# A change to a kernel

A Trainium2 kernel in raw Bass. Each change is traced through the code before it is run; then its result is given, and at the end why.

## The inputs

From the reference program:

~~~python
D_MODEL = 1024
BATCH = 1
SEQ = 256
DEPTH = 2
DEC_BATCH = 8
DEC_SEQ = 4
PAST_LEN = 1024
PAGE_SIZE = 128
HEAD_DIM = 64
N_HEADS_A = D_MODEL // (2 * HEAD_DIM)
N_HEADS_B = D_MODEL // (2 * HEAD_DIM)
W_A = N_HEADS_A * HEAD_DIM
W_B = N_HEADS_B * HEAD_DIM
MIX_WIDTH = W_A + W_B
SPLITS = (W_A, 2 * W_A, 3 * W_A, 3 * W_A + W_B, 3 * W_A + 2 * W_B)
DILATED_BRANCHES = ((128, 1), (512, 4), (2048, 16))
MAX_WINDOW = 2048
Q_BLOCK = 128
D_FF = 2816
N_EXPERTS = 8
TOP_K = 2
D_FF_EXPERT = 3584
N_DENSE = (DEPTH + 1) // 2
N_MOE = DEPTH // 2
DEEPNORM_ALPHA = (2 * DEPTH) ** 0.25
DEEPNORM_BETA = (8 * DEPTH) ** -0.25
SB_BIAS_INIT = -7.0
LN_EPS = 1e-5
RMS_EPS = 1e-6
kernel_name = 'hybrid_dilated_stickbreaking_decode_step'
~~~

The reference program's inputs, by name, type and shape:

~~~text
x_prompt: float32 [1, 256, 1024]
x_sample: float32 [8, 4, 1024]
cache_sb_k: float32 [2, 80, 128, 8, 64]
cache_sb_v: float32 [2, 80, 128, 8, 64]
cache_swa_k: float32 [2, 8, 1024, 8, 64]
cache_swa_v: float32 [2, 8, 1024, 8, 64]
page_table: int32 [8, 8]
w_in: float32 [2, 1024, 3072]
sb_bias: float32 [2, 8]
g_mix_a: float32 [2, 512]
g_mix_b: float32 [2, 512]
w_o: float32 [2, 1024, 1024]
ln_mix_g: float32 [2, 1024]
ln_mix_b: float32 [2, 1024]
ln_ffn_g: float32 [2, 1024]
ln_ffn_b: float32 [2, 1024]
w_gate: float32 [1, 1024, 2816]
w_up: float32 [1, 1024, 2816]
w_down: float32 [1, 2816, 1024]
w_router: float32 [1, 1024, 8]
we_gate: float32 [1, 8, 1024, 3584]
we_up: float32 [1, 8, 1024, 3584]
we_down: float32 [1, 8, 3584, 1024]
~~~

## The kernel

This version passes the check below. Parts that the changes do not touch are left out, as marked.

~~~python
from contextlib import ExitStack
import numpy as np
import concourse.bass as bass
from concourse import mybir
F32 = mybir.dt.float32
I32 = mybir.dt.int32
ALU = mybir.AluOpType
ACT = mybir.ActivationFunctionType
AX = mybir.AxisListType.X
P = 128
D = 1024
KD = D // P
SEQ, NS, DEC = 256, 8, 4
LAYERS = 2
HEADS, HD = 8, 64
HP = HEADS // 2
WID = HEADS * HD
PAST, PAGE = 1024, 128
PAGES = PAST // PAGE
SAMPLE = NS * DEC
ROWS = (P, P, SAMPLE)
T = len(ROWS)
TOK = SEQ + SAMPLE
FF, FFE, EXPERTS = 2816, 3584, 8
CH = 512
FPC = CH // P
SLOT = KD * CH
NSLOT = 7
# ... lines 29 to 36 stand in the diff
SPARSE = 512
SWA_TILES = 5
SWA_KEYS = SWA_TILES * P
KTILES = PAGES + SWA_TILES
GSEQ = P // SAMPLE
GROUPS = NS // GSEQ
SCALE = HD ** -0.5
ALPHA = (2 * LAYERS) ** 0.25
LN_EPS, RMS_EPS = 1e-5, 1e-6
BIG = 1e34
NEG = -1e30
BRANCHES = ((128, 1), (512, 4), (2048, 16))
def position_tables():
    def ln_count(dist):
        n = sum((dist % d == 0) & (dist <= w) for w, d in BRANCHES)
        return np.where((dist >= 0) & (n > 0), np.log(np.maximum(n, 1)), NEG)
    q, k = np.arange(P)[:, None], np.arange(P)[None, :]
    dist = np.concatenate([q - k, q - k + P, q - k], 1)
    slopes = 2.0 ** (-8.0 * np.arange(1, HEADS + 1) / HEADS)
    col = np.arange(SWA_KEYS)
    dense = SPARSE + (SWA_TILES - 1) * (col % P) + col // P
    s = col - (PAST - SPARSE)
    row = np.where(s < 0, dense, 16 * (s % 32) + s // 32)
    far = PAST + np.arange(DEC)[:, None] - row[None, :]
    past = -slopes[:, None, None] * far[None] + ln_count(far)[None]
    i, seq, owner, j = (a.reshape(s) for a, s in ((np.arange(DEC), (DEC, 1, 1, 1)), (np.arange(NS), (1, NS, 1, 1)),
                                                 (np.arange(NS), (1, 1, NS, 1)), (np.arange(DEC), (1, 1, 1, DEC))))
    own = np.where(seq == owner, ln_count(i - j), NEG)
    new_a = -slopes[:, None, None, None, None] * (i - j)[None] + own[None]
    new_b = np.broadcast_to(np.where((seq == owner) & (j < i), 0.0, NEG), new_a.shape)
    r = np.arange(P)
    head, of_group, query = 2 * (r // SAMPLE) + r % 8 // DEC, r % SAMPLE // 8, r % DEC
# ... lines 69 to 73 left out
    tabs = {
# ... lines 75 to 86 left out
        "block_pos": np.broadcast_to(np.array([pos for pos, _ in BLOCK_LIST])[None, :, None], (P, BLOCKS, EXPERTS)),
        "block_first": np.broadcast_to(np.array([BT * k for _, k in BLOCK_LIST])[None, :, None], (P, BLOCKS, EXPERTS)),
        "spill_number": np.broadcast_to(np.arange(SPILL)[None, :, None], (P, SPILL, EXPERTS)),
        "pos_number": np.broadcast_to(np.arange(EXPERTS)[None, :, None], (P, EXPERTS, EXPERTS)),
        "cap_number": np.broadcast_to(np.array(CAP)[None, :, None], (P, EXPERTS, EXPERTS)),
# ... lines 92 to 110 left out
DENSE_CHUNKS = [(c, min(FPC, FF // P - FPC * c)) for c in range(-(-FF // CH))]
DENSE_F = FF // P
DOWN_WHOLE = len(DENSE_CHUNKS) - 2
# ... lines 114 to 119 left out
SAMPLE_UNIT = PROJ_STEPS.index(("sample", None))
PROJ_COPIES = PROJ_UNITS + len(KV_CHUNKS) - 1
WO_UNITS = 2 * (T - 1) + 1
def last_use(c):
    return max([x + 1 for x, step in enumerate(PROJ_STEPS) if step[0] == c] + [SAMPLE_UNIT + 1] * (c in KV_CHUNKS))
# ... lines 125 to 136 left out
def attention_order():
    steps, turned = [], None
    for phase in range(4):
        g = phase % GROUPS
        for n in range(NU):
            if phase == 1 and n == NU - 3:
                steps += [("turn", 0, 0), ("turn", 0, 1)]
# ... lines 144 to 147 left out
            for kind in ("probs", "score"):
                heads = [h for h, at in enumerate(HEAD_PLACES[kind]) if at == (phase, n)]
# ... lines 150 to 153 left out
                steps.append(("weigh", phase - 1))
        if phase < 2:
            steps += [("new_keys", g), ("take_scores", g)]
        else:
            if phase == 2:
                steps += [("turn", 1, 0), ("turn", 1, 1)]
            steps.append(("select", g))
    return steps + [("sum", turned)]
ORDER = attention_order()
def before(kind, step):
    return sum(x[0] == kind for x in ORDER[:ORDER.index(step)])
HEAD_ORDER = [(1, h) for h in range(HEADS)] + [(0, h) for h in range(HEADS)]
UNITS_OF = {"key": 4, "probs": 1}
UNIT_AT, ATT_UNITS = {}, 0
for _step in ORDER:
    UNIT_AT[_step] = ATT_UNITS
    ATT_UNITS += 2 + _step[2] if _step[0] == "turn" else UNITS_OF.get(_step[0], 0)
TP_BANK = {}
for _step in ORDER:
    for _x in range(2 + _step[2] if _step[0] == "turn" else UNITS_OF.get(_step[0], 0)):
        _u = UNIT_AT[_step] + _x
        _k = sum(y[0] == "key" for y in ORDER[:ORDER.index(_step)])
        TP_BANK[_u] = (0, 1, 7)[(4 * _k + _x) % 3] if _step[0] == "key" else None
for _u in range(ATT_UNITS):
    if TP_BANK[_u] is None:
        TP_BANK[_u] = next(b for b in (0, 1) if b != TP_BANK.get(_u - 1))
SCORES = GROUPS * (NU + 1)
OUTS = 4 * GROUPS
LOADS_OF = [{"far": DEC, "near": 1, "half": PAGES // 2}[x[0]] for _ in range(GROUPS) for x in KEY_UNITS]
LOADS_OF += [PAGES // 2 if m else DEC if c == SWA_TILES - 1 else 1 for _ in range(GROUPS) for m, c in VALUE_UNITS]
def unit_landed(L, n):
# ... lines 185 to 191 stand in the diff
    return [c for c in (2 * p, 2 * p + 1) if c < MOE_CHUNKS]
def scattered(steps):
    out, ready, fresh = [], [], []
    for step in steps:
        out.append(step)
        if step[0] in ("G", "U", "D"):
            out += ready[:1]
            ready = ready[1:] + fresh
            fresh = []
        if step[0] == "D" and MOE_STEPS[step[1]][2] == STAGES - 1:
            fresh = [("scatter", step[2], t) for t in range(T)]
    return out + ready + fresh
# ... lines 204 to 225 stand in the diff
            steps.append(("G", at, b))
            if x == 0:
                steps += after_first[at]
        for x, b in enumerate(mine):
            steps.append(("U", at, b))
            if x:
                steps.append(("T", at, mine[x - 1]))
        steps += mid[at]
        for x, b in enumerate(mine):
            if x == max(0, len(mine) - 2):
                steps.append(("T", at, mine[-1]))
            steps.append(("D", at, b))
        steps += end[at]
    return scattered(steps)
MOE_ORDER = expert_order()
def numbered(kinds, sizes=None):
    at, n = {}, 0
    for step in MOE_ORDER:
        if step[0] in kinds:
            at[step] = n
            n += (sizes or {}).get(step[0], 1)
    return at, n
GU_AT, GU_ALL = numbered("GU")
G_AT, G_ALL = numbered("G")
D_AT, D_ALL = numbered("D")
PAIR_BANK = {"T": 1, "gather": 2, "turn": 1, "scatter": 2}
PB_AT, PB_ALL = numbered(PAIR_BANK, PAIR_BANK)
PB_ACT, PB_ACT_ALL = numbered(("T", "gather", "turn"), PAIR_BANK)
ADD_AT, ADD_ALL = numbered(("scatter",), PAIR_BANK)
PB_FREED = {}
# ... lines 256 to 262 stand in the diff
LOADS = [(at, what, c) for at, (_, _, p) in enumerate(MOE_STEPS) for what in "gud" for c in chunks_of(p)]
STEP_LOADS = 3 * MOE_CHUNKS
LOAD_AT = {x: n for n, x in enumerate(LOADS)}
SPILL_LOADS = [(p, what, c) for p in range(STAGES) for what in "gud" for c in chunks_of(p)]
def hybrid_decode_step(nc, ins, outs):
    y_p, y_s, sbk_p, sbv_p, sbk_s, sbv_s, swk_p, swv_p, swk_s, swv_s = outs
    ctx = ExitStack()
    with ctx:
        def sb(name, shape, dt=F32):
            return ctx.enter_context(nc.sbuf_tensor(name, shape, dt))
        def sem(name):
            return ctx.enter_context(nc.semaphore(name))
        ring = sb("ring", [P, NSLOT * SLOT])
        xT = sb("xT", [P, KD * TOK])
        x_tok = sb("x_tok", [P, T, D])
        kv_or_h = sb("kv_or_h", [P, DENSE_F * TOK])
        q_or_o = sb("q_or_o", [P, KD * TOK])
        k_or_ln = sb("k_or_ln", [P, KD * TOK])
        o_or_acc = sb("o_or_acc", [P, T, D])
        prompt_tab = sb("prompt_tab", [P, 3, 3 * P])
        past_bias = sb("past_bias", [P, SWA_KEYS])
        new_bias = sb("new_bias", [P, 2, GROUPS, SAMPLE])
        ident = sb("ident", [P, P])
        sb_probT = sb("sb_probT", [P, GSEQ, PAGES + 1, SAMPLE])
        swa_probT = sb("swa_probT", [P, GSEQ, SWA_TILES + 1, SAMPLE])
        own_head = sb("own_head", [P, HEADS])
        token_of = sb("token_of", [P, GROUPS, SAMPLE])
        g_mix = sb("g_mix", [P, LAYERS, KD])
        sb_bias = sb("sb_bias", [P, LAYERS, HEADS])
        row_head = sb("row_head", [P, HEADS])
        sb_bias_rows = sb("sb_bias_rows", [P, LAYERS])
        stats = sb("stats", [P, 2, 8])
# ... lines 295 to 300 left out
        def bank(b, n=1):
            return psum[:, b * CH:(b + n) * CH]
# ... lines 303 to 307 left out
        ln_gb = k_or_ln[:, 0:2 * D].rearrange("p (a d) -> p a d", a=2)
# ... lines 309 to 312 left out
        for L in range(LAYERS):
            half_slot, stage_slot, work_slot = (ring[:, x * SLOT:(x + 1) * SLOT] for x in WORK_SLOTS[L])
            places = [ring[:, x * SLOT + h * SLOT // 2:x * SLOT + (h + 1) * SLOT // 2]
# ... lines 316 to 321 left out
            att.append(dict(
                units=[x.rearrange("p (a b) -> p a b", b=WID) for x in places],
# ... lines 324 to 332 left out
        XG = FPC * 2 * BT
        xg = [kv_or_h[:, a * XG:(a + 1) * XG].rearrange("p (j h s) -> p j h s", j=FPC, h=2) for a in range(8)]
        hidT = [kv_or_h[:, (8 + a) * XG:(9 + a) * XG].rearrange("p (j h s) -> p j h s", j=FPC, h=2) for a in range(3)]
        pick = kv_or_h[:, 11 * XG:11 * XG + T * P].rearrange("p (t s) -> p t s", t=T)
# ... lines 337 to 339 left out
        y_sb = [q_or_o[:, 2 * CH:3 * CH], q_or_o[:, 3 * CH:4 * CH], extra[:, 0:CH]]
        probs_sb, probs_swa = (x[:, :, :, :].rearrange("p s a b -> p (s a b)") for x in (sb_probT, swa_probT))
        pickT = [x[:, a * TOK:(a + 1) * TOK] for x, n in ((probs_sb, 4), (probs_swa, 2), (past_bias, 2)) for a in range(n)]
# ... lines 343 to 390 left out
        pick_ready = sem("pick_ready")
        e_gu, e_exp, e_used, e_down = sem("expert_gate_up"), sem("expert_exp"), sem("expert_used"), sem("expert_down")
        pb_full, pb_act, y_copied, added = sem("pair_banks_full"), sem("pair_banks_copied"), sem("y_copied"), sem("scatter_added")
# ... lines 394 to 422 left out
        for L in range(LAYERS):
# ... lines 424 to 431 left out
            if L == 0:
                n = 0
                wg, wu = (ins[w][0].rearrange("(k p) f -> p k f", p=P) for w in ("w_gate", "w_up"))
                for c, m in DENSE_CHUNKS:
                    for b, w in enumerate((wg, wu)):
# ... lines 437 to 454 left out
        moe_end = [moe_base[s] + len(range(CYCLE[1].index(s), len(LOADS), NSLOT)) for s in range(NSLOT)]
        def spill_loaded(eng, p, what, c, i):
            n = SPILL_LOADS.index((p, what, c))
# ... lines 458 to 464 left out
        def projection_used(L, slot):
            c = PROJ_SLOTS[L].index(slot)
# ... lines 467 to 471 left out
        def load_pages(eng, L, dst, name, loaded, numbers):
            cache = ins[name][L].rearrange("b n h d -> b n (h d)")
            for j, page in enumerate(numbers):
# ... lines 475 to 498 left out
        def _(sp):
# ... lines 500 to 513 left out
            names = {key: n for n, (key, *_) in enumerate(stream)}
# ... lines 515 to 517 left out
            for a, name in enumerate(("distance", "ln_branches", "strict_mask")):
# ... lines 519 to 526 left out
            for L in range(LAYERS):
# ... lines 528 to 532 left out
                for n in range(2 * NU):
# ... lines 534 to 536 left out
                    if what[0] == "half":
                        first = PAGES * (GSEQ * g + what[1]) + PAGES // 2 * what[2]
                        numbers = page_numbers(sp, range(first, first + PAGES // 2)) if g else held[first:first + PAGES // 2]
# ... lines 540 to 569 left out
                for a, name in enumerate(("ln_mix_g", "ln_mix_b")):
                    sp.dma_start(ln_gb[:, a, :], ins[name][L].partition_broadcast(P)).then_inc(ln_in, 16)
                if L == 0:
                    first = names[L, "g", 0]
                    for n in range(first, names[L, "d", 0]):
                        load(n)
                    sp.wait_ge(ln_done, 2 * T * L + T)
                    for a, name in enumerate(("ln_ffn_g", "ln_ffn_b")):
# ... lines 578 to 580 left out
            def weights_of(what, c, e):
                if what == "d":
                    return wed[bass.ds(e, 1), :, FPC * c:FPC * (c + 1), :].rearrange("o p k f -> (o p) k f")
                return we["gu".index(what)][bass.ds(e, 1), :, :, c * CH:(c + 1) * CH].rearrange("o p k f -> (o p) k f")
            def expert_load(n, e):
                at, what, c = LOADS[n]
# ... lines 587 to 589 left out
                else:
                    before_at, before_what, _ = LOADS[n - NSLOT]
                    last = blocks_of(MOE_STEPS[before_at][1])[-1]
                    if before_what == "d":
                        sp.wait_ge(e_down, D_AT["D", before_at, last] + 1)
                    else:
                        sp.wait_ge(e_gu, GU_AT["GU"["gu".index(before_what)], before_at, last] + 1)
                sp.dma_start(slot_view(s, FPC if what == "d" else KD), weights_of(what, c, e)).then_inc(w_loaded[s], 16)
            def spill_load(n, e, i):
                p, what, c = SPILL_LOADS[n]
                s = ring_slot(n)
                if n >= NSLOT:
                    q, before_what, _ = SPILL_LOADS[n - NSLOT]
                    if before_what == "d":
                        sp.wait_ge(o_down, STAGES * i + (q + 1))
                    else:
                        sp.wait_ge(o_gu, 2 * STAGES * i + (2 * q + 1 + "gu".index(before_what)))
                sp.dma_start(slot_view(s, FPC if what == "d" else KD), weights_of(what, c, e)).then_inc(w_loaded[s], 16)
            sp.wait_ge(masked, 2 * HEADS * LAYERS)
            for dst, name in ((earlier, "earlier"), (ones, "ones"), (slot_number, "slot_number"),
                              (descending, "descending"), (is_token, "is_token"), (key_base, "key_base"),
                              (block_pos, "block_pos"), (block_first, "block_first"), (spill_number, "spill_number"),
                              (pos_number, "pos_number"), (cap_number, "cap_number"), (expert_number, "expert_number")):
                sp.dma_start(dst, ins[name]).then_inc(router_in, 16)
            sp.dma_start(w_router, ins["w_router"][0].rearrange("(k p) e -> p k e", p=P)).then_inc(router_in, 16)
            def planned(at):
                return sp.value_load(plan[0:1, at:at + 1] if isinstance(at, int) else plan[0:1, bass.ds(at, 1)],
                                     min_val=0, max_val=EXPERTS - 1)
            first = next(n for n, (at, _, _) in enumerate(LOADS) if at == 1)
            for n in range(first):
                expert_load(n, 0)
            sp.wait_ge(ln_done, 2 * T + T)
# ... lines 622 to 631 stand in the diff
            with sp.Fori(0, SPILL) as i:
                with sp.If(i < count):
                    e = planned(i + (1 + EXPERTS))
                    sp.wait_ge(o_added, 6 * i + 6)
                    for n in range(len(SPILL_LOADS)):
                        spill_load(n, e, i)
            for t, dst in enumerate((y_p[0, 0:P, :], y_p[0, P:SEQ, :], y_s.rearrange("b t d -> (b t) d"))):
                sp.wait_ge(ln_done, 2 * T * LAYERS - T + t + 1)
                sp.dma_start(dst, x_tok[0:ROWS[t], t, :]).then_inc(stored_y, 16)
            sp.wait_ge(stored_y, 16 * T)
        @block.gpsimd
        def _(pool):
            copies = [(src[L].rearrange("b n h d -> b (n h d)"), dst[L].rearrange("b n h d -> b (n h d)"), b)
                      for L in range(LAYERS)
                      for src, dst in ((ins["cache_swa_k"], swk_s), (ins["cache_swa_v"], swv_s)) for b in range(NS)]
            def shift(done, value):
                src, dst, b = copies.pop(0)
                n = (PAST - DEC) * WID
                pool.wait_ge(done, value)
                pool.dma_start(dst[b, 0:n].rearrange("(a c) -> a c", a=240),
                               src[b, DEC * WID:PAST * WID].rearrange("(a c) -> a c", a=240)).then_inc(shifted, 16)
            for L in range(LAYERS):
                pool.wait_ge(proj_free, PROJ_COPIES * (L + 1))
                if L == 0:
                    pool.wait_ge(tables_in, 16 * 11)
                for g, (prompt, sample) in enumerate(((swk_p, None), (swv_p, None), (sbk_p, sbk_s), (sbv_p, sbv_s))):
                    for t in range(2):
                        pool.dma_start(prompt[L, 0, t * P:(t + 1) * P].rearrange("t h d -> t (h d)"), kv[:, t, g, :])\
                            .then_inc(stored_kv, 16)
                    if sample is not None:
                        pool.dma_start(sample[L].rearrange("b t h d -> (b t) (h d)"), kv[0:SAMPLE, 2, g, :])\
                            .then_inc(stored_kv, 16)
                for w, out in enumerate((swk_s, swv_s)):
# ... lines 665 to 679 left out
        def _(pe):
# ... lines 681 to 686 left out
            def token_to_feature(u, src):
                for t, ready in enumerate(src):
# ... lines 689 to 697 left out
            for L in range(LAYERS):
                pe.wait_ge(tp_free, tp_at[L, "k"])
                for unit, (c, n) in enumerate(PROJ_STEPS, PROJ_UNITS * L):
# ... lines 701 to 733 left out
                def head_scores(n):
# ... lines 735 to 737 left out
                    bank6_free(n, before("sum", ("score", n)))
# ... lines 739 to 747 left out
                def head_sum(n):
                    m, h = HEAD_ORDER[n]
                    pe.wait_ge(tp_free, units + UNIT_AT["probs", n] + 1)
                    bank6_free(before("score", ("sum", n)), n)
# ... lines 752 to 794 left out
                def turn(g, m):
                    u = units + UNIT_AT["turn", g, m]
# ... lines 797 to 806 left out
                def value_unit(g, n):
                    m, c = VALUE_UNITS[n]
                    pT, tiles, vnew = (sb_probT, PAGES, kv[0:SAMPLE, 2, 3, :]) if m else (swa_probT, SWA_TILES, kv[0:SAMPLE, 2, 1, :])
                    if c == 0:
                        pe.wait_ge(tp_free, units + UNIT_AT["turn", g, m] + 2 + m)
# ... lines 812 to 834 left out
                for step in ORDER:
# ... lines 836 to 846 left out
                    elif step[0] == "turn":
                        turn(step[1], step[2])
# ... lines 849 to 857 left out
                for t in range(T - 1):
                    for c, w in enumerate(w_o):
# ... lines 860 to 863 left out
                for k in range(KD // 2):
                    for c, w in enumerate(w_o):
# ... lines 866 to 874 left out
                if L == 0:
                    for c, m in DENSE_CHUNKS:
                        wg, wu = arrived(pe, (L, "g", c)), arrived(pe, (L, "u", c))
                        for j in range(m):
# ... lines 879 to 881 left out
                            for a, w in enumerate((wg, wu)):
# ... lines 883 to 909 left out
                    rest = [(c, m, arrived(pe, (L, "d", c))) for c, m in DENSE_CHUNKS[DOWN_WHOLE:]]
                    for t in range(T):
                        for c, m, w in rest:
# ... lines 913 to 936 left out
            def gather_rows(b):
                for t in range(T):
                    for h in range(2):
                        last = pe.matmul(b[BT * h:BT * h + BT, :], pick[0:ROWS[t], t, 0:BT],
                                         x_tok[0:ROWS[t], t, h * CH:(h + 1) * CH], start=t == 0, stop=t == T - 1)
                return last
            def turn_pick(b):
                for t in range(T):
                    last = pe.transpose(b[:, t * P:t * P + ROWS[t]], pick[0:ROWS[t], t, :], ident[0:ROWS[t], 0:ROWS[t]])
                return last
            def turn_tiles(b, src, n):
                for j in range(n):
                    last = pe.transpose(b[:, j * P:(j + 1) * P], src[:, j * P:(j + 1) * P], ident[:, :])
                return last
            def gate_or_up(b, x, w):
                width = CH if len(w) == 2 else CH // 2
                for k in range(KD):
                    for h in range(2):
                        moving = w[h][:, k, :] if len(w) == 2 else w[0][:, k, h * width:(h + 1) * width]
                        last = pe.matmul(b[BT * h:BT * h + BT, 0:width], x[:, k % FPC, k // FPC, :], moving,
                                         start=k == 0, stop=k == KD - 1)
                return last
            def down_rows(b, hT_of, w, first, final):
                per = FPC * len(w) // 2
                for half in range(2):
                    for j in range(per):
                        f = w[half][:, j, :] if len(w) == 2 else w[0][:, per * half + j, :]
                        for h in range(2):
                            last = pe.matmul(b[BT * h:BT * h + BT, :], hT_of[:, j, half, :], f[:, h * CH:(h + 1) * CH],
                                             start=first and half == 0 and j == 0, stop=final and half == 1 and j == per - 1)
                return last
            def scatter_rows(b, pT, y, t, h):
                rows = slice(BT * h, BT * h + BT)
                return pe.matmul(b[0:ROWS[t], :], pT[rows, t * P:t * P + ROWS[t]], y[rows, :], start=True, stop=True)
            for step in MOE_ORDER:
                if step[0] == "gather":
                    u = PB_AT[step]
                    pe.wait_ge(pick_ready, step[1] + 1)
                    gather_rows(pair_bank(u)).then_inc(pb_full, 1)
                    turn_pick(pair_bank(u + 1)).then_inc(pb_full, 1)
                elif step[0] == "turn":
                    pe.wait_ge(pb_act, PB_ACT["gather", step[1]] + 1)
                    turn_tiles(pair_bank(PB_AT[step]), xstage, FPC).then_inc(pb_full, 1)
                elif step[0] in "GU":
                    _, at, b = step
                    _, pos, p = MOE_STEPS[at]
                    q = GU_AT[step]
                    if p == 0:
                        pe.wait_ge(pb_act, PB_ACT["turn", b] + 1)
                    if q >= 2:
                        pe.wait_ge(e_used, q - 1)
                    w = [expert_loaded(pe, at, "gu"["GU".index(step[0])], c) for c in chunks_of(p)]
                    gate_or_up(bank(4 + q % 2), xg[b % 8], w).then_inc(e_gu, 1)
                elif step[0] == "T":
                    _, at, b = step
                    pe.wait_ge(e_used, GU_AT["U", at, b] + 1)
                    turn_tiles(pair_bank(PB_AT[step]), hid[WHICH[b]], FPC * len(chunks_of(MOE_STEPS[at][2])) // 2)\
                        .then_inc(pb_full, 1)
                elif step[0] == "D":
                    _, at, b = step
                    p = MOE_STEPS[at][2]
                    pe.wait_ge(pb_act, PB_ACT["T", at, b] + 1)
                    there = [x for x in range(b) if Y_BANK[x] == Y_BANK[b]]
                    if p == 0 and there:
                        pe.wait_ge(y_copied, there[-1] + 1)
                    w = [expert_loaded(pe, at, "d", c) for c in chunks_of(p)]
                    down_rows(bank(Y_BANK[b]), hidT[WHICH[b]], w, p == 0, p == STAGES - 1).then_inc(e_down, 1)
                elif step[0] == "scatter":
                    _, b, t = step
                    u = PB_AT[step]
                    pe.wait_ge(pb_act, PB_ACT["gather", b] + 2)
                    pe.wait_ge(y_copied, b + 1)
                    out = [pair_bank(u + h) for h in range(2)]
                    for h in range(2):
                        scatter_rows(out[h], pickT[b % 8], y_sb[b % 3], t, h).then_inc(pb_full, 1)
            pe.wait_ge(plan_ready, 1)
            pe.wait_ge(added, ADD_ALL)
            pe.wait_ge(pb_act, PB_ACT_ALL)
            count = pe.value_load(plan[0:1, 0:1], min_val=0, max_val=SPILL)
            with pe.Fori(0, SPILL) as i:
                with pe.If(i < count):
                    copies = FPC - 1 + STAGES
                    pe.wait_ge(o_pick, i + 1)
                    pe.wait_ge(o_added, 6 * i + 6)
                    gather_rows(bank(6)).then_inc(o_full, 1)
                    turn_pick(bank(7)).then_inc(o_full, 1)
                    pe.wait_ge(o_copied2, copies * i + 2)
                    turn_tiles(bank(6), xstage, FPC).then_inc(o_full, 1)
                    for p in range(STAGES):
                        pe.wait_ge(o_copied2, copies * i + (3 + p))
                        gate_or_up(bank(4), xg[0], [spill_loaded(pe, p, "g", c, i) for c in chunks_of(p)]).then_inc(o_gu, 1)
                        gate_or_up(bank(5), xg[0], [spill_loaded(pe, p, "u", c, i) for c in chunks_of(p)]).then_inc(o_gu, 1)
                        pe.wait_ge(o_used, 2 * STAGES * i + (2 * p + 2))
                        turn_tiles(bank(6), hid[0], FPC * len(chunks_of(p)) // 2).then_inc(o_full, 1)
                        pe.wait_ge(o_copied2, copies * i + (4 + p))
                        down_rows(bank(0), hidT[0], [spill_loaded(pe, p, "d", c, i) for c in chunks_of(p)],
                                  p == 0, p == STAGES - 1).then_inc(o_down, 1)
                    pe.wait_ge(o_y, i + 1)
                    for t in range(T):
                        for h in range(2):
                            scatter_rows(bank((6, 4, 1)[t] + h), pickT[0], y_sb[0], t, h).then_inc(o_scat, 1)
        @block.scalar
        def _(act):
            st = Steps(act, act_step)
            def copy_unit(u, dst, src):
                act.wait_ge(tp_full, u + 1)
                act.copy(dst, src(tp(u))).then_inc(tp_free, 1)
            def to_feature(u, dst, gains=None):
                for t in range(T):
                    r = ROWS[t]
                    for g in range(2):
# ... lines 1048 to 1051 left out
                        if gains is None:
                            act.copy(out, src).then_inc(tp_free, 1)
# ... lines 1054 to 1058 left out
            for L in range(LAYERS):
# ... lines 1060 to 1068 left out
                def head_exponentials(n):
# ... lines 1070 to 1072 left out
                    if m == 0:
                        for q, cols in enumerate((slice(0, P), slice(P, 3 * P))):
# ... lines 1075 to 1079 left out
                def weight_tiles(pT, first, n):
                    return pT[:, :, first:first + n, :].rearrange("p s j (a x) -> p s (j a) x", a=HP)\
# ... lines 1082 to 1094 left out
                for step in ORDER:
# ... lines 1096 to 1113 left out
                    elif step[0] == "turn":
# ... lines 1115 to 1121 left out
                        else:
# ... lines 1123 to 1125 left out
                            act.copy(weight_tiles(swa_probT, 4, 1), of_rows(b[:, 0:P]))
                            act.copy(weight_tiles(swa_probT[0:SAMPLE], 5, 1), of_rows(b[0:SAMPLE, P:2 * P])).then_inc(tp_free, 1)
# ... lines 1128 to 1153 left out
                    to_feature(tp_at[L, "ffn"], xTv)
            act.wait_ge(logits_copied, 1)
            act.activation(vals[:, :, 3:4], vals[:, :, 2:3], ACT.Exp).then_inc(gate_exped, 1)
            def columns(p):
                return CH if len(chunks_of(p)) == 2 else CH // 2
            def flat(x):
                return x.rearrange("p j h s -> p (j h s)")
            for step in MOE_ORDER:
                if step[0] == "gather":
                    u, b = PB_AT[step], step[1]
                    act.wait_ge(pb_full, u + 1)
                    act.copy(xstage, bank(6 + u % 2)).then_inc(pb_act, 1)
                    act.wait_ge(pb_full, u + 2)
                    act.copy(pickT[b % 8], bank(6 + (u + 1) % 2)[:, 0:TOK]).then_inc(pb_act, 1)
                elif step[0] == "turn":
                    u = PB_AT[step]
                    act.wait_ge(pb_full, u + 1)
                    act.copy(flat(xg[step[1] % 8]), bank(6 + u % 2)).then_inc(pb_act, 1)
                elif step[0] == "G":
                    q, g = GU_AT[step], G_AT[step]
                    n = columns(MOE_STEPS[step[1]][2])
                    act.wait_ge(e_gu, q + 1)
                    if g >= 2:
                        act.wait_ge(e_used, GU_AT[next(x for x in G_AT if G_AT[x] == g - 2)] + 1)
                    act.activation(gate_r[g % 2][:, 0:n], bank(4 + q % 2)[:, 0:n], ACT.Exp, scale=-1.0).then_inc(e_exp, 1)
                elif step[0] == "T":
                    u, n, x = PB_AT[step], columns(MOE_STEPS[step[1]][2]), WHICH[step[2]]
                    last = last_before(MOE_ORDER, step, lambda y: y[0] == "D" and WHICH[y[2]] == x)
                    if last is not None:
                        act.wait_ge(e_down, D_AT[last] + 1)
                    act.wait_ge(pb_full, u + 1)
                    act.copy(flat(hidT[x])[:, 0:n], bank(6 + u % 2)[:, 0:n]).then_inc(pb_act, 1)
                elif step[0] == "D" and MOE_STEPS[step[1]][2] == STAGES - 1:
                    b = step[2]
                    act.wait_ge(e_down, D_AT[step] + 1)
                    if b >= 3:
                        act.wait_ge(pb_full, PB_AT["scatter", b - 3, T - 1] + 2)
                    act.copy(y_sb[b % 3], bank(Y_BANK[b])).then_inc(y_copied, 1)
            act.wait_ge(plan_ready, 1)
            count = act.value_load(plan[0:1, 0:1], min_val=0, max_val=SPILL)
            with act.Fori(0, SPILL) as i:
                with act.If(i < count):
                    full = FPC - 1 + STAGES
                    act.wait_ge(o_full, full * i + 1)
                    act.copy(xstage, bank(6)).then_inc(o_copied2, 1)
                    act.wait_ge(o_full, full * i + 2)
                    act.copy(pickT[0], bank(7)[:, 0:TOK]).then_inc(o_copied2, 1)
                    act.wait_ge(o_full, full * i + 3)
                    act.copy(flat(xg[0]), bank(6)).then_inc(o_copied2, 1)
                    for p in range(STAGES):
                        n = columns(p)
                        act.wait_ge(o_gu, 2 * STAGES * i + (2 * p + 1))
                        act.activation(gate_r[0][:, 0:n], bank(4)[:, 0:n], ACT.Exp, scale=-1.0).then_inc(o_exp, 1)
                        act.wait_ge(o_full, full * i + (4 + p))
                        act.copy(flat(hidT[0])[:, 0:n], bank(6)[:, 0:n]).then_inc(o_copied2, 1)
                    act.wait_ge(o_down, STAGES * i + STAGES)
                    act.copy(y_sb[0], bank(0)).then_inc(o_y, 1)
            for t in range(T):
                act.wait_ge(var_ready, 3 * T + t + 1)
                act.activation(norm[0:ROWS[t], t, 23:24], norm[0:ROWS[t], t, 22:23], ACT.Sqrt).then_inc(ln_root, 1)
        @block.vector
        def _(v):
            st = Steps(v, dve_step)
            def add_quarters(h, done):
                x = x_tok[0:SAMPLE, T - 1, h * CH:(h + 1) * CH]
                st.did(v.scalar_tensor_tensor(x, x, ALPHA, bank(6)[quarter(h, 0), :], ALU.mult, ALU.add))
                v.tensor_tensor(x, x, bank(6)[quarter(h, 1), :], ALU.add).then_inc(done, 1)
            def layer_norm(t, base, gb_in, st):
                r = ROWS[t]
                x = x_tok[0:r, t, :]
                n = norm[0:r, t, :]
                for h in range(2):
                    st.did(v.bn_stats(n[:, 6 + 6 * h:12 + 6 * h], x[:, h * CH:(h + 1) * CH]))
# ... lines 1227 to 1233 left out
            for L in range(LAYERS):
                for unit, (c, n) in enumerate(PROJ_STEPS, PROJ_UNITS * L):
# ... lines 1236 to 1240 left out
                    elif c in KV_CHUNKS:
                        v.tensor_copy(kv[:, n, KV_CHUNKS.index(c), :], b).then_inc(proj_free, 1)
# ... lines 1243 to 1432 left out
            def make_pick(rank, done, steps):
                for t in range(T):
                    last = v.tensor_scalar(pick[0:ROWS[t], t, :], slot_number[0:ROWS[t], :], rank(t), None, ALU.is_equal)
# ... lines 1436 to 1442 left out
            for n, hot in enumerate((hot1, hot2)):
# ... lines 1444 to 1464 left out
            make_pick(lambda t: ranks[0:ROWS[t], t, 0:1], pick_ready, st)
            def each(x, n):
                return x.unsqueeze(1).to_broadcast([P, n, EXPERTS])
            tokens, key, pos, cap, extra_blocks, upto, first = (per_expert[:, a, :] for a in range(7))
# ... lines 1469 to 1471 left out
            st.did(v.reduce_sum(pos.unsqueeze(2), square, AX))
            st.did(v.tensor_tensor(at_pos, pos_number, each(pos, EXPERTS), ALU.is_equal))
# ... lines 1474 to 1476 left out
            st.did(v.reduce_sum(cap.unsqueeze(2), square.rearrange("p q e -> p e q"), AX))
            st.did(v.tensor_scalar(extra_blocks, tokens, 0.0, None, ALU.is_gt))
            for p in range(1, -(-TOK // BT)):
                st.did(v.scalar_tensor_tensor(extra_blocks, tokens, float(BT * p), extra_blocks, ALU.is_gt, ALU.add))
            st.did(v.tensor_tensor(extra_blocks, extra_blocks, cap, ALU.subtract))
            st.did(v.tensor_scalar(extra_blocks, extra_blocks, 0.0, None, ALU.max))
            st.did(v.tensor_scalar(first, extra_blocks, 0.0, None, ALU.mult))
            st.did(v.tensor_tensor_scan(upto, extra_blocks, first, 0.0, ALU.add, ALU.add))
            st.did(v.tensor_tensor(first, upto, extra_blocks, ALU.subtract))
            spill_of, spill_first, spill_wide = (x[:, BLOCKS:NI, :] for x in (of_item, first_rank, wide))
            st.did(v.tensor_tensor(spill_first, spill_number, each(first, SPILL), ALU.subtract))
            st.did(v.tensor_tensor(spill_of, spill_first, each(extra_blocks, SPILL), ALU.is_lt))
            st.did(v.tensor_scalar(spill_wide, spill_first, 0.0, None, ALU.is_ge))
            st.did(v.tensor_tensor(spill_of, spill_of, spill_wide, ALU.mult))
            st.did(v.tensor_tensor(spill_wide, spill_of, expert_number[:, 0:SPILL, :], ALU.mult))
            st.did(v.reduce_sum(plan_f[:, 1 + EXPERTS:1 + EXPERTS + SPILL].unsqueeze(2), spill_wide, AX))
            st.did(v.tensor_copy(plan_f[:, 0:1], upto[:, EXPERTS - 1:EXPERTS]))
            v.tensor_copy(plan[0:1, :], plan_f[0:1, :]).then_inc(plan_ready, 1)
            st.did(v.tensor_tensor(spill_first, spill_first, each(cap, SPILL), ALU.add))
            st.did(v.tensor_scalar(spill_first, spill_first, float(BT), None, ALU.mult))
            st.did(v.tensor_copy(first_rank[:, 0:BLOCKS, :], block_first))
            st.did(v.tensor_tensor(of_item[:, 0:BLOCKS, :], block_pos, each(pos, BLOCKS), ALU.is_equal))
            for t in range(T):
                st.did(v.tensor_tensor(wide, each(ranks[:, t, :], NI), first_rank, ALU.subtract))
                st.did(v.tensor_tensor(wide, wide, of_item, ALU.mult))
                st.did(v.reduce_sum(rank_of[:, t, :].unsqueeze(2), wide, AX))
                st.did(v.tensor_tensor(wide, each(gates[:, t, :], NI), of_item, ALU.mult))
                st.did(v.reduce_sum(gate_of[:, t, :].unsqueeze(2), wide, AX))
            def swish(r, b, dst, steps):
                steps.did(v.tensor_scalar(r, r, BIG, 1.0, ALU.min, ALU.add))
                steps.did(v.reciprocal(r, r))
                return v.tensor_tensor(dst, r, b, ALU.mult)
            def columns(p):
                return CH if len(chunks_of(p)) == 2 else CH // 2
            for step in MOE_ORDER:
                if step[0] == "pick" and step[1]:
                    b = step[1]
                    v.wait_ge(pb_full, PB_AT["gather", b - 1] + 2)
                    make_pick(lambda t: rank_of[0:ROWS[t], t, b:b + 1], pick_ready, st)
                elif step[0] == "G":
                    _, at, b = step
                    n, q, g, x = columns(MOE_STEPS[at][2]), GU_AT[step], G_AT[step], WHICH[b]
                    last = last_before(MOE_ORDER, step, lambda y: y[0] == "T" and WHICH[y[2]] == x)
                    if last is not None:
                        v.wait_ge(pb_full, PB_AT[last] + 1)
                    v.wait_ge(e_exp, g + 1)
                    swish(gate_r[g % 2][:, 0:n], bank(4 + q % 2)[:, 0:n], hid[x][:, 0:n], st).then_inc(e_used, 1)
                elif step[0] == "U":
                    _, at, b = step
                    n, q, x = columns(MOE_STEPS[at][2]), GU_AT[step], WHICH[b]
                    v.wait_ge(e_gu, q + 1)
                    v.wait_ge(e_used, q)
                    v.tensor_tensor(hid[x][:, 0:n], hid[x][:, 0:n], bank(4 + q % 2)[:, 0:n], ALU.mult).then_inc(e_used, 1)
                elif step[0] == "scatter":
                    _, b, t = step
                    for h in range(2):
                        n, u = ADD_AT[step] + h, PB_AT[step] + h
                        if n >= 6:
                            v.wait_ge(added, n - 5)
                        v.wait_ge(pb_full, u + 1)
                        acc = o_or_acc[0:ROWS[t], t, h * CH:(h + 1) * CH]
                        v.scalar_tensor_tensor(acc, bank(6 + u % 2)[0:ROWS[t], :], gate_of[0:ROWS[t], t, b:b + 1],
                                               acc, ALU.mult, ALU.add).then_inc(added, 1)
            v.wait_ge(added, ADD_ALL)
            K = 2 + 2 * STAGES
            entry = st.n
            v.wait_ge(plan_ready, 1)
            count = v.value_load(plan[0:1, 0:1], min_val=0, max_val=SPILL)
            with v.Fori(0, SPILL) as i:
                with v.If(i < count):
                    st.base, st.n = K * i, entry
                    v.wait_ge(o_added, 6 * i + 6)
                    make_pick(lambda t: rank_of[0:ROWS[t], t, :][:, bass.ds(i + BLOCKS, 1)], o_pick, st)
                    for p in range(STAGES):
                        n = columns(p)
                        v.wait_ge(o_exp, STAGES * i + (p + 1))
                        swish(gate_r[0][:, 0:n], bank(4)[:, 0:n], hid[0][:, 0:n], st).then_inc(o_used, 1)
                        v.wait_ge(o_gu, 2 * STAGES * i + (2 * p + 2))
                        v.wait_ge(o_used, 2 * STAGES * i + (2 * p + 1))
# ... lines 1556 to 1573 left out
def kernel(**inputs):
# ... lines 1575 to 1589 left out
    outs = [nc.dram_tensor(f"out_{i}", shape, _mybir.dt.float32, kind="ExternalOutput").ap()
            for i, shape in enumerate(_OUTS)]
# ... lines 1592 to 1594 left out
~~~

## The check

Each version is built for the chip and then run in the instruction-level simulator with its race detector on. The run must end, and the outputs must be finite and agree with the reference within bounds. A version can fail by a data race, a semaphore race, a deadlock, NaN or inf, wrong values, a read of memory that it has not written, or a refusal by the build. The simulator fills memory that was never written with NaN and refuses most reads of bytes that still belong to an earlier tile.

## Change 1, to the kernel above

~~~diff
--- before.py
+++ after.py
@@ -29,8 +29,8 @@
 TOP_K = 2
 BT = 64
 CAP = (2, 3, 2, 1, 1, 1, 1, 1)
-PAIRS = ((0, 7), (1, 6), (2, 5), (3, 4))
-BLOCK_LIST = [(pos, k) for pair in PAIRS for pos in pair for k in range(CAP[pos])]
+SETS = ((0, 7), (1, 6, 3), (2, 5, 4))
+BLOCK_LIST = [(pos, k) for some in SETS for pos in some for k in range(CAP[pos])]
 BLOCKS = len(BLOCK_LIST)
 SPILL = 5
 NI = BLOCKS + SPILL
@@ -185,7 +185,11 @@
     same = range(2 * NU) if n < 2 * NU else range(2 * NU, UNITS)
     return 16 * sum(LOADS_OF[x] * (L + (x <= n)) for x in same if x % POSITIONS == n % POSITIONS)
 STAGES = -(-MOE_CHUNKS // 2)
-MOE_STEPS = [(pair, pos, p) for pair in PAIRS for p in range(STAGES) for pos in pair]
+def interleaved(heavy, *lights):
+    rest = [(pos, p) for pos in lights for p in range(STAGES)]
+    n = len(lights)
+    return [x for p in range(STAGES) for x in [(heavy, p)] + rest[n * p:n * p + n]]
+MOE_STEPS = [(some, *x) for some in SETS for x in interleaved(*some)]
 def blocks_of(pos):
     return [b for b, (q, _) in enumerate(BLOCK_LIST) if q == pos]
 def chunks_of(p):
@@ -204,22 +208,24 @@
 def expert_order():
     n = len(MOE_STEPS)
     after_first, mid, end = ([[] for _ in range(n + 2)] for _ in range(3))
-    early = blocks_of(PAIRS[0][0])
+    early = blocks_of(SETS[0][0])
     steps = [("pick", early[0]), ("gather", early[0]), ("turn", early[0])]
     for b in early[1:]:
         after_first[0] += [("pick", b), ("gather", b), ("turn", b)]
-    for b in blocks_of(PAIRS[0][1]):
+    for b in blocks_of(SETS[0][1]):
         after_first[0] += [("pick", b)]
         mid[0] += [("gather", b)]
         end[0] += [("turn", b)]
-    per = 2 * STAGES
-    for i, (heavy, light) in enumerate(PAIRS):
+    for i, some in enumerate(SETS):
+        first = MOE_STEPS.index((some, some[0], 0))
+        places = [(first + 5, b) for pos in some[2:] for b in blocks_of(pos)]
         if i:
-            for k, b in enumerate(blocks_of(heavy) + blocks_of(light)):
-                at = per * (i - 1) + 2 + k
-                after_first[at] += [("pick", b)]
-                mid[at] += [("gather", b)]
-                end[at] += [("turn", b)]
+            before = MOE_STEPS.index((SETS[i - 1], SETS[i - 1][0], 0))
+            places += [(before + 2 + k, b) for k, b in enumerate(blocks_of(some[0]) + blocks_of(some[1]))]
+        for at, b in places:
+            after_first[at] += [("pick", b)]
+            mid[at] += [("gather", b)]
+            end[at] += [("turn", b)]
     for at, (_, pos, p) in enumerate(MOE_STEPS):
         mine = blocks_of(pos)
         for x, b in enumerate(mine):
@@ -256,7 +262,7 @@
 for _step, _u in PB_AT.items():
     for _x in range(PAIR_BANK[_step[0]]):
         PB_FREED[_u + _x] = ("added", ADD_AT[_step] + _x + 1) if _step[0] == "scatter" else ("act", PB_ACT[_step] + _x + 1)
-Y_BANK = {b: 3 if pos == pair[1] else k for pair in PAIRS for pos in pair for k, b in enumerate(blocks_of(pos))}
+Y_BANK = {b: 3 if pos in some[1:] else k for some in SETS for pos in some for k, b in enumerate(blocks_of(pos))}
 WHICH = {b: k for b, (_, k) in enumerate(BLOCK_LIST)}
 def last_before(order, step, same):
     return next((x for x in reversed(order[:order.index(step)]) if same(x)), None)
@@ -622,10 +628,10 @@
             for a, name in enumerate(("ln_ffn_g", "ln_ffn_b")):
                 sp.dma_start(ln_gb[:, a, :], ins[name][1].partition_broadcast(P)).then_inc(ln_in, 16)
             sp.wait_ge(plan_ready, 1)
-            for pair in PAIRS:
-                e = {pos: planned(1 + pos) if pos else 0 for pos in pair}
+            for some in SETS:
+                e = {pos: planned(1 + pos) if pos else 0 for pos in some}
                 for n in range(first, len(LOADS)):
-                    if MOE_STEPS[LOADS[n][0]][0] == pair:
+                    if MOE_STEPS[LOADS[n][0]][0] == some:
                         expert_load(n, e[MOE_STEPS[LOADS[n][0]][1]])
             sp.wait_ge(e_down, D_ALL)
             count = sp.value_load(plan[0:1, 0:1], min_val=0, max_val=SPILL)
~~~

### Trace

1. The hunks, in order.
   - `PAIRS` becomes `SETS = ((0, 7), (1, 6, 3), (2, 5, 4))`, and `BLOCK_LIST` follows it, so block numbers change (the `block_pos` and `block_first` tables are built from it).
   - `MOE_STEPS` now comes from `interleaved`.
   - `expert_order` places picks, gathers and turns by `places`; this sets the order on `pick_ready`, `pb_full`, `pb_act` and the pair banks 6 and 7.
   - `Y_BANK` sends every light block to bank 3 and heavy blocks to bank k.
   - The SP queue reads up to three expert numbers per set and loads the ring by set.

2. Block numbers. With `CAP = (2, 3, 2, 1, 1, 1, 1, 1)`:
   - pos 0 has b0, b1
   - pos 7 has b2
   - pos 1 has b3, b4, b5
   - pos 6 has b6
   - pos 3 has b7
   - pos 2 has b8, b9
   - pos 5 has b10
   - pos 4 has b11

   `BLOCKS` is 12 as before, so `NI` stays 17 and table shapes are unchanged.

3. Step numbers. FFE 3584 over CH 512 gives 7 chunks (`MOE_CHUNKS` itself is not printed), hence `STAGES` 4.
   - Set 0 gives steps 0 to 7: (0,0), (7,0), (0,1), (7,1), up to (7,3), as before.
   - For set 1, `rest` is (6,0..3) then (3,0..3) and n = 2. Steps 8 to 19 are (1,0), (6,0), (6,1), (1,1), (6,2), (6,3), (1,2), (3,0), (3,1), (1,3), (3,2), (3,3).
   - Set 2 gives steps 20 to 31 in the same pattern.
   - The total is 32, as before, and every (pos, p) appears once. The slice `rest[n * p:n * p + n]` loses nothing.

4. Do names or tuples break the build? `(some, *x)` is a triple, and `MOE_STEPS.index((some, some[0], 0))` finds steps 0, 8 and 20. The local name `before` in `expert_order` shadows the function `before(kind, step)` only there, and the printed body never calls that function. `after_first` has n + 2 = 34 lists, and the largest index used is 25. This closes.

5. Placement of picks.
   - For i = 0, `some[2:]` is empty, so nothing is placed by the loop.
   - For i = 1, `first` is 8, so b7 goes at step 13. `before` is 0, so b3, b4, b5 and b6 go at steps 2, 3, 4 and 5.
   - For i = 2, `first` is 20, so b11 goes at 25. `before` is 8, so b8, b9 and b10 go at 10, 11 and 12.

   Is b7 gathered before its use? Its first G is at step 15, after 13, so data would be early enough. The pick order in the step list, however, is 0 to 6, then 8, 9, 10, then 7, then 11.

6. Does any wait assume picks in number order? VectorE runs `v.wait_ge(pb_full, PB_AT["gather", b - 1] + 2)` before the pick of b. TensorE runs `pe.wait_ge(pick_ready, step[1] + 1)` before the gather of b. The first is a threshold on gather b - 1, the second a count of all picks.

   At b3 these agree: the pick waits for gather 2, which sits in step 0's `mid`, and the gather needs `pick_ready` 4. At b6 the pick is at step 5, gather 5 is at step 4, and the count needed is 7. These close.

7. At b8, step 10. VectorE reaches ("pick", 8) after the first G of step 10 and waits for `pb_full` to reach `PB_AT["gather", 7] + 2`. `numbered` gives positions in `MOE_ORDER`, so gather 7, in `mid[13]`, has a number above that of gather 8 in `mid[10]`. Only TensorE's pair-bank steps, taken in list order, raise `pb_full`, so that value needs TensorE to pass gather 7.

   TensorE arrives at ("gather", 8) first and waits for `pick_ready` ≥ 9. Picks issued by then are b0 to b6, so the semaphore stands at 7. Pick 8 cannot run, and even after it the count would be 8.

   Could another engine raise `pick_ready`? The printed code passes it only to `make_pick` on VectorE, once in the opening call and once per later pick. TensorE waits on VectorE, and VectorE waits on a later TensorE instruction. This is a cycle on every schedule.

8. Other counts by block number. ScalarE copies y at the last D of a block: b0 and b1 at step 6, b2 at 7, b6 at 13, then b3, b4, b5 at 17.
   - The scatter of b6 waits `pe.wait_ge(y_copied, b + 1)`, that is 7, and it is inserted after the first steps past 13. Only 4 copies could be done before step 17.
   - For ("D", 15, 7) with p = 0, `there` is [2, 6], so it waits for `y_copied` 7, with at most 4 possible.
   - ScalarE's copy for b6 waits `PB_AT["scatter", 3, T - 1] + 2`, a scatter that comes after step 17.

   These are three more cycles, so reordering only the picks would not complete the run.

9. Does a race or bad read come before step 10? Steps 0 to 9 keep their (pos, p) order and blocks 0 to 6 keep their numbers. `Y_BANK` for b3 to b5 is 0, 1, 2 and for b6 is 3, as before, and D at p = 0 still waits for `y_copied` of the same bank. `WHICH` for b6 is 0, sharing `hid[0]` with b3, as before.

   From step 10 the G wait on `last_before` T and the T wait on the last D are computed from the list, so they follow the new order. The pair-bank frees rest on `PB_FREED`, also derived; the code that applies them is left out.

10. SP loads. The new order of `LOADS` follows `MOE_STEPS`, and the `else` branch of `expert_load` waits on the user of load n - `NSLOT` through `GU_AT` or `D_AT`. Registers: three `planned` reads for a set instead of two, with bounds 0 to 7. SP then stalls behind the hang, with no access of its own at fault.

11. Weighing. The cycle at gather 8 and pick 8 is certain and met first; the `y_copied` and scatter counts would follow. No printed line shows an earlier race or refusal. The forecast is that the kernel stops with TensorE and VectorE waiting on each other at step 10 of the expert phase.

Verdict before the run: it deadlocks (chance of passing: 2 in 100).

### Result

The version deadlocked.

~~~text
DeadlockException: Deadlock detected!
simulate(): machine quiescent with 10 timeline(s) still parked — deadlock:
  Core 0: PE waits for DVE, DVE waits for PE.
  The program has branches, so an instruction said to be still to come may never run.
  Core 0: PE is stuck at I-9162 (EventSemaphore, just before kernel.py:946): pick_ready (Sem174) is 7 and must be >= 9. DVE I-14699 (TensorScalarPtr, kernel.py:1441) would add 1, but comes 2 instructions after I-14697, where DVE is stuck; 4 more instructions would add to it.
  Core 0: DVE is stuck at I-14697 (TensorScalarPtr, kernel.py:1441): pair_banks_full (Sem179) is 55 and must be >= 71. PE I-9168 (Matmult, kernel.py:946) would add 1, but comes 6 instructions after I-9162, where PE is stuck; 100 more instructions would add to it.
  Core 0: SP is stuck at I-15841 (FusedRegOps, just before kernel.py:603): expert_down (Sem178) is 16 and must be >= 17. PE I-9197 (Matmult, kernel.py:971) would add 1, but comes 31 instructions after I-9162, where PE is stuck; 31 more instructions would add to it.
  Core 0: PL is stuck at I-15425 (EventSemaphore): barrier_Pool_Activation_PE_DVE_SP_ga
~~~

## Trying a fix

Step 7 found this cycle: PE needs `pick_ready` 9 at 7, and DVE needs `pair_banks_full` 71 at 55. Step 8's `y_copied` faults would follow. Pick and copy orders differ, so no renumbering serves both; each count, and the `y_sb` slots, need list positions.

~~~diff
--- before.py
+++ after.py
@@ -245,4 +245,6 @@
     return scattered(steps)
 MOE_ORDER = expert_order()
+PICKS = [step[1] for step in MOE_ORDER if step[0] == "pick"]
+Y_ORDER = [step[2] for step in MOE_ORDER if step[0] == "D" and MOE_STEPS[step[1]][2] == STAGES - 1]
 def numbered(kinds, sizes=None):
     at, n = {}, 0
@@ -978,5 +980,5 @@
                 if step[0] == "gather":
                     u = PB_AT[step]
-                    pe.wait_ge(pick_ready, step[1] + 1)
+                    pe.wait_ge(pick_ready, PICKS.index(step[1]) + 1)
                     gather_rows(pair_bank(u)).then_inc(pb_full, 1)
                     turn_pick(pair_bank(u + 1)).then_inc(pb_full, 1)
@@ -1005,5 +1007,5 @@
                     there = [x for x in range(b) if Y_BANK[x] == Y_BANK[b]]
                     if p == 0 and there:
-                        pe.wait_ge(y_copied, there[-1] + 1)
+                        pe.wait_ge(y_copied, Y_ORDER.index(there[-1]) + 1)
                     w = [expert_loaded(pe, at, "d", c) for c in chunks_of(p)]
                     down_rows(bank(Y_BANK[b]), hidT[WHICH[b]], w, p == 0, p == STAGES - 1).then_inc(e_down, 1)
@@ -1012,8 +1014,8 @@
                     u = PB_AT[step]
                     pe.wait_ge(pb_act, PB_ACT["gather", b] + 2)
-                    pe.wait_ge(y_copied, b + 1)
+                    pe.wait_ge(y_copied, Y_ORDER.index(b) + 1)
                     out = [pair_bank(u + h) for h in range(2)]
                     for h in range(2):
-                        scatter_rows(out[h], pickT[b % 8], y_sb[b % 3], t, h).then_inc(pb_full, 1)
+                        scatter_rows(out[h], pickT[b % 8], y_sb[Y_ORDER.index(b) % 3], t, h).then_inc(pb_full, 1)
             pe.wait_ge(plan_ready, 1)
             pe.wait_ge(added, ADD_ALL)
@@ -1193,7 +1195,8 @@
                     b = step[2]
                     act.wait_ge(e_down, D_AT[step] + 1)
-                    if b >= 3:
-                        act.wait_ge(pb_full, PB_AT["scatter", b - 3, T - 1] + 2)
-                    act.copy(y_sb[b % 3], bank(Y_BANK[b])).then_inc(y_copied, 1)
+                    turn_y = Y_ORDER.index(b)
+                    if turn_y >= 3:
+                        act.wait_ge(pb_full, PB_AT["scatter", Y_ORDER[turn_y - 3], T - 1] + 2)
+                    act.copy(y_sb[turn_y % 3], bank(Y_BANK[b])).then_inc(y_copied, 1)
             act.wait_ge(plan_ready, 1)
             count = act.value_load(plan[0:1, 0:1], min_val=0, max_val=SPILL)
@@ -1518,5 +1521,5 @@
                 if step[0] == "pick" and step[1]:
                     b = step[1]
-                    v.wait_ge(pb_full, PB_AT["gather", b - 1] + 2)
+                    v.wait_ge(pb_full, PB_AT["gather", PICKS[PICKS.index(b) - 1]] + 2)
                     make_pick(lambda t: rank_of[0:ROWS[t], t, b:b + 1], pick_ready, st)
                 elif step[0] == "G":
~~~

Pick 8 now waits for gather 6 and gather 8 for eight picks. Copies run b0, b1, b2, b6, b3, b4, b5, b7, b10, b8, b9, b11; each copy's slot predecessor is scattered earlier in the list. Within each `Y_BANK` the block numbers still ascend, so `there` holds. The `b % 8` slots are reused only after their old blocks end. The remaining risk is a block-number count in left-out lines; passing is likely. Chance of passing: 88 in 100.

The patched version passed the check.

The pass confirms that waits counted by list position complete, with no reported race or wrong value; the patched version was not run on a chip. The patch cures the fault and keeps the new sets and their order. The `y_copied` hunks were not run without the others, so none is proven alone. `there[-1]` still picks the last block by number, which holds only while numbers within a bank ascend in copy order.

## Why change 1 failed

A counting semaphore holds how many increments have landed, not which blocks made them. A wait built from a block's number therefore names the intended block only where the numbers follow the order that raises the semaphore. Elsewhere it may ask for too little or too much; here it asks for an increment that cannot come until the waiting instruction has run. The rule comes from the code.

Before the change, picks and finishing copies ran in block order, so `b + 1` was the count, and `b - 1` and `b - 3` were the right predecessors. That agreement protected these lines, and no printed line states it.

A chip would likely hang too, since the Trainium skill's "Debugging Trainium Hangs" names unsatisfiable semaphore waits as a cause; not run.

The trace in hindsight. Step 7 decided it: the message prints the two waits that the step names, each engine held by a later instruction of the other. Step 10's stall of SP is in the message as well.

Step 8's further cycles through `y_copied` and the scatter of b3 were not run, because the kernel stopped first. The code supports them: only b0, b1, b2 and b6 have their last D before step 17, against a wait for 7, and the scatter of b3, for which the copy of b6 waits, comes after step 17. The patched version does not have them, since `Y_ORDER` counts in finishing order.

Step 9 rested on left-out lines for the use of `PB_FREED`; no race was reported before the stop, and the patched version passed with the race detector on.

To carry over. When a change reorders scheduled items, check every wait whose value or predecessor is made from the item's number (b + 1, b - 1, b - 3) against the item's new position in the order that raises the semaphore, and check each buffer slot taken from the number (`b % 3`) against the order in which the slots are filled and freed.
